# Router tail: PSUM bank placement for the last token tile, split wait before the router matmuls, and a fused tie-break in the routing maximum

A Trainium2 kernel in raw Bass, reviewed for correctness before it was run.

## The reference

~~~python
import math
import jax, jax.numpy as jnp
from jax import lax
import numpy as np
D_MODEL = 1024
BATCH = 1
SEQ = 256
DEPTH = 1
DEC_BATCH = 8
DEC_SEQ = 8
PAST_LEN = 2048
PAGE_SIZE = 128
D_CONF = D_MODEL
CONF_KERNEL = 31
D_SSM = D_MODEL
SSM_HEAD_DIM = 64
SSM_HEADS = D_SSM // SSM_HEAD_DIM
SSM_GROUPS = 2
SSM_HPG = SSM_HEADS // SSM_GROUPS
SSM_STATE = 128
SSM_CONV = 4
SSD_CHUNK = 128
XBC_DIM = D_SSM + 2 * SSM_GROUPS * SSM_STATE
D_MIX = D_CONF + D_SSM
IN_COLS = 2 * D_CONF + D_SSM + XBC_DIM + SSM_HEADS
MOE_GROUPS = 4
EXPERTS_PER_GROUP = 8
N_EXPERTS = MOE_GROUPS * EXPERTS_PER_GROUP
TOP_K_INNER = 2
D_EXPERT = D_MODEL // 2
EPS = 1e-6
kernel_name = 'hymba_conformer_ssd_hmoe_step'
def rmsnorm(x, g):
    xf = x.astype(jnp.float32)
    y = xf * lax.rsqrt(jnp.mean(xf * xf, axis=-1, keepdims=True) + EPS)
    return (y * g.astype(jnp.float32)).astype(x.dtype)
def layernorm(x, g, b):
    xf = x.astype(jnp.float32)
    mu = jnp.mean(xf, axis=-1, keepdims=True)
    xc = xf - mu
    y = xc * lax.rsqrt(jnp.mean(xc * xc, axis=-1, keepdims=True) + EPS)
    return (y * g.astype(jnp.float32) + b.astype(jnp.float32)).astype(x.dtype)
def causal_dwconv(buf, u, w, b):
    full = jnp.concatenate([buf.astype(u.dtype), u], axis=1)
    out = lax.conv_general_dilated(full, w[:, None, :].astype(u.dtype), window_strides=(1,),
                                   padding='VALID', dimension_numbers=('NWC', 'WIO', 'NWC'),
                                   feature_group_count=u.shape[-1])
    new_buf = full[:, full.shape[1] - (w.shape[0] - 1):]
    return out + b.astype(u.dtype), new_buf
def ssd_scan(x, dt, a, b_in, c_in, h0, chunk):
    bt, L = x.shape[0], x.shape[1]
    nc = L // chunk
    f32 = jnp.float32
    def chunked(t):
        return t.astype(f32).reshape((bt, nc, chunk) + t.shape[2:])
    xc, dtc, bc, cc = chunked(x), chunked(dt), chunked(b_in), chunked(c_in)
    acum = jnp.cumsum(dtc * a.astype(f32), axis=2)
    xdt = xc * dtc[..., None]
    causal = jnp.tril(jnp.ones((chunk, chunk), dtype=bool))[None, None, :, :, None, None]
    seg = acum[:, :, :, None] - acum[:, :, None, :]
    decay = jnp.exp(jnp.where(causal, seg, -jnp.inf))
    cb = jnp.einsum('bcign,bcjgn->bcijg', cc, bc)
    y_diag = jnp.einsum('bcijg,bcijgr,bcjgrp->bcigrp', cb, decay, xdt)
    decay_to_end = jnp.exp(acum[:, :, -1:] - acum)
    states = jnp.einsum('bcjgn,bcjgr,bcjgrp->bcgrpn', bc, decay_to_end, xdt)
    chunk_decay = jnp.exp(acum[:, :, -1])
    def step(h, inp):
        s, d = inp
        return d[..., None, None] * h + s, h
    h_last, h_prev = lax.scan(step, h0.astype(f32),
                              (jnp.moveaxis(states, 1, 0), jnp.moveaxis(chunk_decay, 1, 0)))
    h_prev = jnp.moveaxis(h_prev, 0, 1)
    y_off = jnp.einsum('bcign,bcigr,bcgrpn->bcigrp', cc, jnp.exp(acum), h_prev)
    y = (y_diag + y_off).reshape(x.shape)
    return y.astype(x.dtype), h_last.astype(h0.dtype)
def mixer(h, conf_buf, ssm_buf, ssm_h, w_in, conf_dw_w, conf_dw_b, conf_ln_g, conf_ln_b,
          ssm_conv_w, ssm_conv_b, dt_bias, a_log, d_skip, ssm_norm_g, w_out):
    bt, L, _ = h.shape
    proj = jnp.einsum('bld,de->ble', h, w_in.astype(h.dtype))
    i1, i2, i3, i4 = D_CONF, 2 * D_CONF, 2 * D_CONF + D_SSM, 2 * D_CONF + D_SSM + XBC_DIM
    u_a, u_b, z, xbc, dt_raw = proj[..., :i1], proj[..., i1:i2], proj[..., i2:i3], proj[..., i3:i4], proj[..., i4:]
    u = u_a * jax.nn.sigmoid(u_b)
    v, conf_buf_new = causal_dwconv(conf_buf, u, conf_dw_w, conf_dw_b)
    v = jax.nn.silu(layernorm(v, conf_ln_g, conf_ln_b))
    xbc_c, ssm_buf_new = causal_dwconv(ssm_buf, xbc, ssm_conv_w, ssm_conv_b)
    xbc_c = jax.nn.silu(xbc_c)
    xs = xbc_c[..., :D_SSM].reshape(bt, L, SSM_GROUPS, SSM_HPG, SSM_HEAD_DIM)
    bs = xbc_c[..., D_SSM:D_SSM + SSM_GROUPS * SSM_STATE].reshape(bt, L, SSM_GROUPS, SSM_STATE)
    cs = xbc_c[..., D_SSM + SSM_GROUPS * SSM_STATE:].reshape(bt, L, SSM_GROUPS, SSM_STATE)
    dt = jax.nn.softplus(dt_raw.astype(jnp.float32) + dt_bias.astype(jnp.float32))
    dt = dt.reshape(bt, L, SSM_GROUPS, SSM_HPG)
    a = -jnp.exp(a_log.astype(jnp.float32)).reshape(SSM_GROUPS, SSM_HPG)
    h0 = ssm_h.reshape(bt, SSM_GROUPS, SSM_HPG, SSM_HEAD_DIM, SSM_STATE)
    chunk = math.gcd(L, SSD_CHUNK)
    y, h_new = ssd_scan(xs, dt, a, bs, cs, h0, chunk)
    y = y + d_skip.astype(y.dtype).reshape(SSM_GROUPS, SSM_HPG, 1) * xs
    yz = (y.reshape(bt, L, D_SSM) * jax.nn.silu(z)).reshape(bt, L, SSM_GROUPS, D_SSM // SSM_GROUPS)
    yz = rmsnorm(yz, jnp.ones((D_SSM // SSM_GROUPS,), jnp.float32)).reshape(bt, L, D_SSM)
    y_ssm = yz * ssm_norm_g.astype(yz.dtype)
    out = jnp.einsum('ble,ed->bld', jnp.concatenate([v, y_ssm], axis=-1), w_out.astype(h.dtype))
    h_new = h_new.reshape(bt, SSM_HEADS, SSM_HEAD_DIM, SSM_STATE)
    return out, conf_buf_new, ssm_buf_new, h_new
def hier_moe(h, rg_w, rg_b, re_w, re_b, w_gate, w_up, w_down):
    shp = h.shape
    t = h.reshape(-1, shp[-1])
    tf = t.astype(jnp.float32)
    lg = tf @ rg_w.astype(jnp.float32) + rg_b.astype(jnp.float32)
    pg = jax.nn.softmax(lg, axis=-1)
    grp = jnp.argmax(lg, axis=-1)
    g1 = jnp.take_along_axis(pg, grp[:, None], axis=-1)
    le_all = jnp.einsum('td,gde->tge', tf, re_w.astype(jnp.float32)) + re_b.astype(jnp.float32)
    le = jnp.take_along_axis(le_all, grp[:, None, None], axis=1)[:, 0]
    top_v, top_i = lax.top_k(le, TOP_K_INNER)
    g2 = jax.nn.softmax(top_v, axis=-1)
    eid = grp[:, None] * EXPERTS_PER_GROUP + top_i
    combine = jnp.sum(jax.nn.one_hot(eid, N_EXPERTS, dtype=jnp.float32) * (g1 * g2)[..., None], axis=1)
    combine = combine.astype(t.dtype)
    acc = jnp.zeros_like(t)
    for e in range(N_EXPERTS):
        hid = jax.nn.silu(t @ w_gate[e].astype(t.dtype)) * (t @ w_up[e].astype(t.dtype))
        acc = acc + combine[:, e:e + 1] * (hid @ w_down[e].astype(t.dtype))
    return acc.reshape(shp)
def setup_inputs(seed: int = 0) -> dict:
    key = jax.random.key(seed)
    ks = jax.random.split(key, 32)
    n = jax.random.normal
    f = jnp.float32
    dt0 = jnp.exp(jax.random.uniform(ks[10], (DEPTH, SSM_HEADS), f, math.log(1e-3), math.log(1e-1)))
    return {
        'x_prompt': n(ks[0], (BATCH, SEQ, D_MODEL), f),
        'x_sample': n(ks[1], (DEC_BATCH, DEC_SEQ, D_MODEL), f),
        'state_conf_conv': n(ks[2], (DEPTH, DEC_BATCH, CONF_KERNEL - 1, D_CONF), f),
        'state_ssm_conv': n(ks[3], (DEPTH, DEC_BATCH, SSM_CONV - 1, XBC_DIM), f),
        'state_ssm': 0.5 * n(ks[4], (DEPTH, DEC_BATCH, SSM_HEADS, SSM_HEAD_DIM, SSM_STATE), f),
        'ln_mix': 1.0 + 0.02 * n(ks[5], (DEPTH, D_MODEL), f),
        'w_in': n(ks[6], (DEPTH, D_MODEL, IN_COLS), f) * D_MODEL ** -0.5,
        'conf_dw_w': n(ks[7], (DEPTH, CONF_KERNEL, D_CONF), f) * CONF_KERNEL ** -0.5,
        'conf_dw_b': 0.02 * n(ks[8], (DEPTH, D_CONF), f),
        'conf_ln_g': 1.0 + 0.02 * n(ks[9], (DEPTH, D_CONF), f),
        'conf_ln_b': 0.02 * n(ks[11], (DEPTH, D_CONF), f),
        'ssm_conv_w': n(ks[12], (DEPTH, SSM_CONV, XBC_DIM), f) * SSM_CONV ** -0.5,
        'ssm_conv_b': 0.02 * n(ks[13], (DEPTH, XBC_DIM), f),
        'ssm_dt_bias': dt0 + jnp.log(-jnp.expm1(-dt0)),
        'ssm_a_log': jnp.log(jax.random.uniform(ks[14], (DEPTH, SSM_HEADS), f, 1.0, 16.0)),
        'ssm_d': 1.0 + 0.1 * n(ks[15], (DEPTH, SSM_HEADS), f),
        'ssm_norm_g': 1.0 + 0.02 * n(ks[16], (DEPTH, D_SSM), f),
        'w_out': n(ks[17], (DEPTH, D_MIX, D_MODEL), f) * D_MIX ** -0.5,
        'ln_ffn': 1.0 + 0.02 * n(ks[18], (DEPTH, D_MODEL), f),
        'router_group_w': n(ks[19], (DEPTH, D_MODEL, MOE_GROUPS), f) * D_MODEL ** -0.5,
        'router_group_b': 0.01 * n(ks[20], (DEPTH, MOE_GROUPS), f),
        'router_expert_w': n(ks[21], (DEPTH, MOE_GROUPS, D_MODEL, EXPERTS_PER_GROUP), f) * D_MODEL ** -0.5,
        'router_expert_b': 0.01 * n(ks[22], (DEPTH, MOE_GROUPS, EXPERTS_PER_GROUP), f),
        'expert_w_gate': n(ks[23], (DEPTH, N_EXPERTS, D_MODEL, D_EXPERT), f) * D_MODEL ** -0.5,
        'expert_w_up': n(ks[24], (DEPTH, N_EXPERTS, D_MODEL, D_EXPERT), f) * D_MODEL ** -0.5,
        'expert_w_down': n(ks[25], (DEPTH, N_EXPERTS, D_EXPERT, D_MODEL), f) * D_EXPERT ** -0.5,
        'ln_final': 1.0 + 0.02 * n(ks[26], (D_MODEL,), f),
    }
def reference(x_prompt, x_sample, state_conf_conv, state_ssm_conv, state_ssm,
              ln_mix, w_in, conf_dw_w, conf_dw_b, conf_ln_g, conf_ln_b,
              ssm_conv_w, ssm_conv_b, ssm_dt_bias, ssm_a_log, ssm_d, ssm_norm_g, w_out,
              ln_ffn, router_group_w, router_group_b, router_expert_w, router_expert_b,
              expert_w_gate, expert_w_up, expert_w_down, ln_final):
    bp = x_prompt.shape[0]
    xp, xs = x_prompt, x_sample
    pc, ps, ph, sc, ss, sh = [], [], [], [], [], []
    for l in range(DEPTH):
        lw = (w_in[l], conf_dw_w[l], conf_dw_b[l], conf_ln_g[l], conf_ln_b[l],
              ssm_conv_w[l], ssm_conv_b[l], ssm_dt_bias[l], ssm_a_log[l], ssm_d[l], ssm_norm_g[l], w_out[l])
        mw = (router_group_w[l], router_group_b[l], router_expert_w[l], router_expert_b[l],
              expert_w_gate[l], expert_w_up[l], expert_w_down[l])
        zc = jnp.zeros((bp, CONF_KERNEL - 1, D_CONF), xp.dtype)
        zs = jnp.zeros((bp, SSM_CONV - 1, XBC_DIM), xp.dtype)
        zh = jnp.zeros((bp, SSM_HEADS, SSM_HEAD_DIM, SSM_STATE), state_ssm.dtype)
        mp, c1, c2, c3 = mixer(rmsnorm(xp, ln_mix[l]), zc, zs, zh, *lw)
        xp = xp + mp
        xp = xp + hier_moe(rmsnorm(xp, ln_ffn[l]), *mw)
        msm, d1, d2, d3 = mixer(rmsnorm(xs, ln_mix[l]), state_conf_conv[l], state_ssm_conv[l], state_ssm[l], *lw)
        xs = xs + msm
        xs = xs + hier_moe(rmsnorm(xs, ln_ffn[l]), *mw)
        pc.append(c1); ps.append(c2); ph.append(c3)
        sc.append(d1); ss.append(d2); sh.append(d3)
    y_prompt = rmsnorm(xp, ln_final)
    y_sample = rmsnorm(xs, ln_final)
    return (y_prompt, y_sample, jnp.stack(pc), jnp.stack(ps), jnp.stack(ph),
            jnp.stack(sc), jnp.stack(ss), jnp.stack(sh))
_drawn_inputs = setup_inputs
def setup_inputs(seed=0):
    import zlib
    import numpy as np
    out = dict(_drawn_inputs(seed))
    spreads = {}
    factors = {'conf_ln_g': 12.785,
     'conf_ln_b': 12.994,
     'ssm_norm_g': 9.822,
     'router_group_b': 24.202,
     'router_expert_b': 20.039,
     'ln_final': 7.836,
     'ln_ffn': 5.954}
    for name, (base, spread) in spreads.items():
        noise = np.random.default_rng([zlib.crc32(name.encode()), seed]).standard_normal(out[name].shape)
        drawn = base * np.exp(spread * noise) if base else spread * noise
        out[name] = __import__('jax').numpy.asarray(drawn.astype(out[name].dtype))
    for name, factor in factors.items():
        out[name] = (out[name] * factor).astype(out[name].dtype)
    return out
~~~

## The kernel before

This version passed the check below.

Parts that the change does not touch are left out, as marked.

~~~python
from contextlib import ExitStack
import concourse.bass as bass
from concourse import mybir
ALU = mybir.AluOpType
ACT = mybir.ActivationFunctionType
AX = mybir.AxisListType
F32 = mybir.dt.float32
I32 = mybir.dt.int32
P = 128
D = 1024
KD = D // P
TP = 256
NB, TB = 8, 8
TS = NB * TB
T = TP + TS
TILES = [(0, 128), (128, 128), (256, 64)]
NC = D // P
KW = 31
HIST = KW - 1
SW = 4
SH = SW - 1
H, HD, NS, G = 16, 64, 128, 2
XBC = D + 2 * G * NS
XC_N = XBC // P
C_UA, C_UB, C_Z, C_X, C_DT = 0, D, 2 * D, 3 * D, 3 * D + XBC
SEQ_W = HIST + TB
U_W = HIST + TP + NB * SEQ_W
XSEQ_W = SH + TB
X_W = SH + TP + NB * XSEQ_W
EPS = 1e-6
NE, EG, NG = 32, 8, 4
FE = 512
CAP = 64
MAXPASS = T // CAP
NC_POOL = 6
BIG = 8192.0
R = 6
UNIT = 4096
UNITS = ["ub0", "ua0", "ub1", "ua1", "x0", "x1", "x2", "z0", "z1", "o0", "o1", "o2", "o3"]
N_MIX = len(UNITS)
def expert_units():
    units = []
    for i in range(NE // 2):
        units += [(m, 2 * i + j) for j in range(2) for m in range(2)]
        if i:
            units += [(2, 2 * i - 2), (2, 2 * i - 1)]
    return units + [(2, NE - 2), (2, NE - 1)]
EXPERT = expert_units()
E_AT = {unit: j for j, unit in enumerate(EXPERT)}
R_DWB, R_LNG, R_LNB, R_NG, N_PAR = KW, KW + 1, KW + 2, KW + 3, KW + 4
N_SPAR = SW + 1 + NB * SH
STATE_ORDER = [b + NB // 2 * j for b in range(NB // 2) for j in range(2)]
def bank_jobs():
    jobs = [(("xt", r, q), "dve") for r in range(3) for q in range(2)]
    for half in range(2):
        for c0 in (4 * half, 4 * half + 2):
            jobs += [(("in", b, c), "act") for b in "ba" for c in (c0, c0 + 1)]
            if c0 == 0:
                jobs += [(("par",), "act"), (("spar",), "act")]
                jobs += [(("cst", h, q), "act") for h in range(2) for q in range(2)]
        if half == 0:
            jobs += [(("in", "dt", 0), "act")]
        else:
            jobs += [(("dtT",), "act")]
    for c in range(XC_N):
        jobs += [(("in", "x", c), "act")]
        if c == 1:
            jobs += [(("us", q), "act") for q in range(2)]
    def z(c):
        return [(("in", "z", c), "act")]
    def scan_a(r):
        own = [(("xT", r, q), "dve") for q in range(2)] + [(("bc", r), "dve"), (("ac", r), "act")]
        return own + [(("seg", r, q), "act") for q in range(4)]
    jobs += z(0) + z(1)
    jobs += [(("xs", q), "act") for q in range(3)]
    jobs += z(2) + [(("mean4",), "act")] + z(3) + [(("mean",), "dve")] + z(4)
    jobs += scan_a(0)[0:2] + z(5) + scan_a(0)[2:] + z(6) + [(("var4",), "act")] + scan_a(1) + [(("eb", q), "act") for q in range(2)]
    jobs += [(("var",), "act")] + z(7)
    jobs += [((kind, 0, q), "act") for kind in ("yd", "st") for q in range(2)]
    jobs += [(("xT2",), "dve"), (("bc2",), "dve"), (("ac2",), "act"), (("seg2",), "act")]
    jobs += [(("eb2", g), "act") for g in range(G)]
    jobs += [(("hpT", q), "act") for q in range(2)] + [(("st", 1, q), "dve") for q in range(2)]
    jobs += [(("yo", q), "dve") for q in range(2)] + [(("yd", 1, q), "dve") for q in range(2)]
    jobs += [(("yds", g), "dve") for g in range(G)]
    for b in STATE_ORDER:
        jobs += [(("h0T", b, 0), "act"), (("h0T", b, 1), "dve")]
    jobs += [(("yos",), "dve"), (("yoT",), "dve")]
    for c in range(2):
        jobs += [(("sts", c, q), "dve") for q in range(2)]
    jobs += [((name,), "act") for name in ("rms4", "rms14", "rms", "rms1")]
    for c in range(2, NC):
        jobs += [(("sts", c, q), "dve") for q in range(2)]
    jobs += [(("out", 0, q), "dve") for q in range(2)] + [(("out", 1, 0), "dve")]
    jobs += [(("h2", 0, q), "dve") for q in range(2)] + [(("out", 1, 1), "dve")]
    jobs += [(("h2", 1, q), "dve") for q in range(2)] + [(("outs",), "dve")]
    jobs += [(("lg",), "dve")] + [(("h2", 2, q), "dve") for q in range(2)]
    jobs += [(("lg2",), "dve"), (("rank",), "dve"), (("first",), "dve"), (("slots",), "dve")]
    return jobs
JOBS = bank_jobs()
J = {name: n for n, (name, _) in enumerate(JOBS)}
N_CONV = J[("ac", 0)]
OUT_JOBS = [("out", r, q) for r in range(2) for q in range(2)] + [("outs",)]
def bank_table():
    fixed = {("yos",): 2, ("mean",): 3}
    aside = {J[("mean",)]: [("mean",)], J[("h0T", 0, 0)]: [("yos",)], J[("yoT",)]: OUT_JOBS, J[("h2", 0, 0)]: [("lg",)]}
    until = {name: J[name] + 1 for name in (("yos",), ("lg",))}
    until.update({name: len(JOBS) for name in OUT_JOBS})
    until[("mean",)] = J[("seg", 0, 2)]
    banks, prev, last, held, own = [], [], {}, {}, {}
    b = -1
    for n, (name, _) in enumerate(JOBS):
        for wide in aside.get(n, []):
            k = 3 + OUT_JOBS.index(wide) if wide in OUT_JOBS else fixed.get(wide, (b + 1) % 8)
            while held.get(k, 0) > n:
                k = (k + 1) % 8
            own[wide], held[k] = k, until[wide]
            b = k
        if name in own:
            k = own[name]
        else:
            b = (b + 1) % (6 if n < N_CONV else 8)
            while held.get(b, 0) > n:
                b = (b + 1) % 8
            k = b
        banks.append(k)
        prev.append(last.get(k))
        last[k] = n
    return banks, prev
BANK, PREV = bank_table()
def moe_jobs():
    tokens = lambda i: [("tokens", (i, h), "xgt", 2 * i + h + 1) for h in range(2)]
    down = lambda i: [("down", 2 * i + j, "yo", 2 * i + j + 1) for j in range(2)]
    jobs = tokens(0)
    for i in range(NE // 2):
        jobs += [("gate", 2 * i + j, "hid", 2 * i + j + 1) for j in range(2)]
        jobs += tokens(i + 1) if i + 1 < NE // 2 else []
        jobs += down(i - 1) if i else []
        jobs += [("hidden", i, "hidt", i + 1)]
    return jobs + down(NE // 2 - 1)
MOE_JOBS = moe_jobs()
M = {(kind, at): n for n, (kind, at, _, _) in enumerate(MOE_JOBS)}
RANK = {}
for _who in ("act", "dve"):
    for _i, _n in enumerate([n for n, (_, who) in enumerate(JOBS) if who == _who]):
        RANK[_n] = _i
def build(nc, A, O):
    hn_dram = nc.dram_tensor("hn_scratch", (T, D), F32).ap()
    with ExitStack() as ctx:
        def sb(name, shape, dt=F32):
            return ctx.enter_context(nc.sbuf_tensor(name, shape, dt))
        sems = {}
        def S(name):
            if name not in sems:
                sems[name] = ctx.enter_context(nc.semaphore("s_" + name))
            return sems[name]
        bank = [ctx.enter_context(nc.psum_tensor(f"bank{i}", [P, 512], F32)) for i in range(8)]
        ring = sb("ring", [P, R, UNIT])
        xv = sb("x_v_y", [P, 3 * D + 2 * NC * T])
        xtf, vy = xv[:, 0:3 * D], xv[:, 3 * D:]
        xt = xtf.rearrange("p (r d) -> p r d", r=3)
        ra = sb("region_a", [P, NC * U_W + KD * T])
        rb = sb("region_b", [P, XC_N * X_W])
        zz = sb("zz", [P, NC, T])
        xcx = sb("xcx", [P, XC_N * (T + SH + TS)])
        vv, yt = (vy[:, NC * T * i:NC * T * i + NC * T].rearrange("p (c t) -> p c t", c=NC) for i in range(2))
        xc = xcx[:, 0:XC_N * T].rearrange("p (c t) -> p c t", c=XC_N)
        xs = xcx[:, XC_N * T:].rearrange("p (c t) -> p c t", c=XC_N)
        xsf = xcx[:, XC_N * T:]
        flat = lambda t: t[:, :, :].rearrange("p c t -> p (c t)")
        zf, vf, xcf, yf = flat(zz), vy[:, 0:NC * T], xcx[:, 0:XC_N * T], vy[:, NC * T:]
        ident = sb("ident", [P, P])
        masks = sb("masks", [P, 5 * P])
        tri, later, before, ones = (masks[:, P * i:P * i + P] for i in range(4))
        trib, laterb = (masks[:, 4 * P + TS * i:4 * P + TS * i + TS] for i in range(2))
        bmask = sb("bmask", [P, NB])
        bmask4 = sb("bmask4", [P, NB // 2])
        par = sb("par", [P, NC, N_PAR])
        spar = sb("spar", [P, XC_N, SW + 1])
        lnmix = sb("lnmix", [P, KD])
        lnffn = sb("lnffn", [P, KD])
        dtb = sb("dtb", [P, H])
        alog = sb("alog", [P, H])
        dsk = sb("dsk", [P, NC])
        ssq = sb("ssq", [P, 8])
# ... lines 185 to 346 left out
        def _(sp_):
# ... lines 348 to 354 left out
            last = {"ub0": ("in", "b", 3), "ua0": ("in", "a", 3), "ub1": ("in", "b", 7), "ua1": ("in", "a", 7),
                    "x0": ("in", "x", 3), "x1": ("in", "x", 7), "x2": ("in", "x", 11),
                    "z0": ("in", "z", 3), "z1": ("in", "z", 7)}
            col = {"ub": C_UB, "ua": C_UA, "x": C_X, "z": C_Z}
            def slot_free(n):
                if n >= R:
# ... lines 361 to 367 left out
            def load_unit(n):
# ... lines 369 to 371 left out
                else:
                    c0 = col[kind] + 512 * i
                    dst, src = ring[:, n % R, :].rearrange("p (k c) -> p k c", k=KD), w_in[:, :, c0:c0 + 512]
                sp_.dma_start(dst, src).then_inc(ring_in[n % R], 16)
# ... lines 376 to 405 left out
            sp_.dma_start(O["new_ssm_prompt"][0, 0].rearrange("(c h) p n -> (h p) c n", c=NC), hp)\
                .then_inc(S("hp_out"), 16)
            sp_.wait_ge(filled, J[("yos",)] + 1)
            load_unit(n_o0 + 1)
            sp_.wait_ge(S("v_norm"), 1)
# ... lines 411 to 431 left out
            for m in range(4, R):
                slot_free(N_MIX + m)
                load_expert(m + 2)
            sp_.wait_ge(filled, J[("lg2",)] + 1)
            load_expert(n_slot - 3)
            def load_half(j, h, sem):
# ... lines 438 to 484 left out
        def _(pool):
# ... lines 486 to 539 left out
            for c in range(NC):
                gate(c)
                for _ in range({1: 4, 3: 8, 5: 6}.get(c, 0)):
                    tap(k)
                    k += 1
# ... lines 545 to 638 left out
        def _(pe):
# ... lines 640 to 806 left out
            z_tile(3)
            total("mean", lnr)
            z_tile(4)
            scan_x(0)
# ... lines 811 to 854 left out
            pe.wait_ge(S("cm"), 1)
            yos = take(pe, "yos")
            def states_T(b):
                for q in range(2):
                    pt = take(pe, "h0T", b, q)
                    for k in range(4):
                        ins = pe.transpose(pt[:, P * k:P * k + P], h0[4 * q + k][:, b, :], ident[:, :])
                    ins.then_inc(filled, 1)
            for b in STATE_ORDER[0:2]:
                states_T(b)
            for i in range(NB // 2):
                for b in STATE_ORDER[2 * i + 2:2 * i + 4]:
                    states_T(b)
                for g in range(G):
                    for j in range(2):
                        b = STATE_ORDER[2 * i + j]
                        after_read(pe, "h0T", b, g)
                        rows, c0 = TS * g + 32 * j, TS * b + 32 * j
                        ins = pe.matmul(yos[rows:rows + 32, :], cm[:, g, c0:c0 + 32],
                                        h0t[(2 * i + j) % 4][:, 512 * g:512 * g + 512],
                                        start=i == 0, stop=i == NB // 2 - 1)
                ins.then_inc(S("yos_b") if i < NB // 2 - 1 else filled, 1)
            def sample_rows_T():
                after_read(pe, "yos")
                pt = take(pe, "yoT")
                for k in range(4):
                    ins = pe.transpose(pt[:, P * k:P * k + P], yob[:, P * k:P * k + P], ident[:, :])
                ins.then_inc(filled, 1)
            def state_update(c):
                g = c // 4
                pe.wait_ge(S("xw2"), 1)
                pe.wait_ge(S("bm"), 1)
                for q in range(2):
                    rows = slice(TS * g + 32 * q, TS * g + 32 * q + 32)
                    pt = take(pe, "sts", c, q)
                    pe.matmul(pt[:, :].rearrange("p (b n) -> p b n", b=4), xw2[rows, P * (c % 4):P * (c % 4) + P],
                              bm[rows, :, :], start=True, stop=True).then_inc(filled, 1)
            ob = [take(pe, "out", r, q) for r in range(2) for q in range(2)] + [take(pe, "outs")]
            def out_rows(c, r, q):
                w = landed(pe, f"o{c // 4}").rearrange("p (c n) -> p c n", c=4)[:, c % 4, 512 * q:512 * q + 512]
                mix = vv[:, c, toks(r)] if c < NC else yt[:, c - NC, toks(r)]
                dst = ob[2 * r + q][:, :] if r < 2 else ob[4][64 * q:64 * q + 64, :]
                return pe.matmul(dst, mix, w, start=c == 0, stop=c == 2 * NC - 1)
            for c in range(2 * NC - 4):
                if c < NC:
                    pe.wait_ge(S("v_done"), c + 1)
                if c == NC:
                    pe.wait_ge(S("y_done"), 1)
                for r in range(3):
                    for q in range(2):
                        ins = out_rows(c, r, q)
                if c % 4 == 3:
                    ins.then_inc(S("wo_used"), 1)
                if c == 0:
                    sample_rows_T()
                if 1 <= c < 3:
                    state_update(c - 1)
                if c == 2:
                    pe.wait_ge(S("ysq"), 1)
                    chunk_sums("rms4", [sq[:, k, :] for k in range(4)])
                    chunk_sums("rms14", [sq[:, 4 + k, :] for k in range(4)])
                if c == 3:
                    total("rms", rs[:, 0, :])
                    total("rms1", rs[:, 1, :])
                if 4 <= c < NC + 2:
                    state_update(c - 2)
            def last_chunks(r, halves):
                for c in range(2 * NC - 4, 2 * NC):
                    for q in halves:
                        ins = out_rows(c, r, q)
                ins.then_inc(filled, 1)
            def h2_T(r):
                n = TILES[r][1]
                pe.wait_ge(S("x2"), r + 1)
                for q in range(2):
                    pt = take(pe, "h2", r, q)
                    for k in range(4):
                        ins = pe.transpose(pt[:, P * k:P * k + n], xt[0:n, r, 4 * q + k:D:KD], ident[0:n, 0:n])
                    ins.then_inc(filled, 1)
            def logits(pt, r):
                t0, n = TILES[r]
                after_read(pe, "h2", r, 1)
                for k in range(KD):
                    ins = pe.matmul(pt[0:n, 36 * r:36 * r + 36], h2t[:, k, t0:t0 + n], wr[:, k, :],
                                    start=k == 0, stop=k == KD - 1)
                return ins
            for q in range(2):
                last_chunks(0, [q])
            last_chunks(1, [0])
            h2_T(0)
            last_chunks(1, [1])
            pe.wait_ge(S("wr_in"), 16 * 7)
            pt = take(pe, "lg")
            logits(pt, 0)
            h2_T(1)
            last_chunks(2, range(2))
            logits(pt, 1).then_inc(filled, 1)
            h2_T(2)
            logits(take(pe, "lg2"), 2).then_inc(filled, 1)
            def residual(r, halves=range(2)):
                n = TILES[r][1]
                pe.wait_ge(S("x2"), r + 1)
                for q in halves:
                    dst = acc[2 * r + q][:, :] if r < 2 else acc[4][TS * q:TS * q + TS, :]
                    ins = pe.matmul(dst, ident[0:n, 0:n], xt[0:n, r, 512 * q:512 * q + 512], start=True, stop=False)
                return ins
            residual(0)
            residual(1, [0])
            pe.wait_ge(S("chosen"), 1)
            pt = take(pe, "rank")
            def counts(m, r, to, n=1, **st):
                k = TILES[r][1]
                return pe.matmul(pt[:, NE * to:NE * (to + n)].rearrange("p (a e) -> p a e", e=NE), m[0:k, :],
                                 bc(aa[0:k, r:r + 1, :], [k, n, NE]), **st)
            counts(ones, 0, 1, 3, start=True, stop=False)
            counts(before, 0, 0, start=False, stop=False)
            counts(before, 1, 1, start=False, stop=False)
            counts(ones, 1, 2, 2, start=False, stop=False)
            counts(before, 2, 2, start=False, stop=False)
            counts(ones, 2, 3, start=False, stop=True).then_inc(filled, 1)
            residual(2)
            pe.wait_ge(S("first"), 1)
            pt = take(pe, "first")
            for r in range(3):
                n = TILES[r][1]
                ins = pe.matmul(pt[:, 0:1], first[0:n, r, :], tokid[0:n, r:r + 1], start=r == 0, stop=r == 2)
            ins.then_inc(filled, 1)
            residual(1, [1]).then_inc(S("kept"), 1)
            def slot_values(pt):
                for n_, (r, w) in enumerate([(r, w) for r in range(3) for w in range(2)]):
                    n = TILES[r][1]
                    for h in range(2):
                        ins = pe.matmul(pt[CAP * h:CAP * h + CAP, 0:2 * NE], osel[0:n, w, r, :],
                                        val[0:n, w, r, :, :].rearrange("p c e -> p (c e)"),
                                        start=n_ == 0, stop=n_ == 5)
                return ins
            pe.wait_ge(S("osel"), 1)
            slot_values(take(pe, "slots")).then_inc(filled, 1)
            after_read(pe, "first")
            pe.wait_ge(free["act"], len([1 for _, who in JOBS if who == "act"]))
            def tokens_T(i, h):
                to = job_free(pe, "tokens", (i, h))
                for k in range(4):
                    ins = pe.transpose(to[:, P * k:P * k + P], gat[:, 4 * h + k:D:KD], ident[:, :])
                ins.then_inc(S("xg_T"), 1)
            def tokens_T_more():
                for k in range(KD):
                    ins = pe.transpose(b_t[:, CAP * k:CAP * k + CAP], gat[0:CAP, k:D:KD], ident[0:CAP, 0:CAP])
                return ins
            def carry_wait():
                pe.transpose(b_t[:, 0:P], ident[:, :], ident[:, :])
            def gate_up(to, x, wg, wu, first=False):
                for k in range(KD):
                    st = dict(start=k == 0, stop=k == KD - 1)
                    if first and k == 4:
                        pe.wait_ge(S("xgt"), 2)
                    pe.matmul(to[0:CAP, :], x[:, k, :], wg[:, FE * k:FE * k + FE], **st)
                    ins = pe.matmul(to[CAP:P, :], x[:, k, :], wu[:, FE * k:FE * k + FE], **st)
                    if first and k == 3:
# ... lines 1014 to 1046 left out
            PARTS = [(2, 0), (2, 1), (0, 0), (0, 1), (1, 0), (1, 1)]
# ... lines 1048 to 1377 left out
        def _(dve):
# ... lines 1379 to 1383 left out
            tt_ = lambda out, a, b, op: dve.tensor_tensor(out, a, b, op)
            stt = lambda out, a, s_, b, op0, op1: dve.scalar_tensor_tensor(out=out, in0=a, scalar=s_, in1=b,
                                                                           op0=op0, op1=op1)
            def x_scaled(r):
# ... lines 1388 to 1406 left out
            def conv(src, dst, w, bias_row, taps, chunks, ready, sem, step, between=None):
                n = 0
                for c0 in range(0, chunks, 2):
# ... lines 1410 to 1412 left out
                    for k in range(taps):
                        for c in (c0, c0 + 1):
# ... lines 1415 to 1420 left out
                            else:
                                dve.wait_ge(step, n if k == taps - 1 and c > c0 else n - 1)
                                ins = stt(o, v, w[:, c, k:k + 1], acc, ALU.mult, ALU.add)
                            if k < taps - 1:
                                ins.then_inc(step, 1)
# ... lines 1426 to 1429 left out
            def softplus(c0):
                if c0 == 4:
# ... lines 1432 to 1434 left out
                    link(tt_(dtk[:, :, :], dtk[:, :, :], bc(dtb[:, :].unsqueeze(1), [P, 3, H]), ALU.add))
                    stt(sp[:, 0, :], d48, -1.0, d48, ALU.mult, ALU.max).then_inc(S("dt_abs"), 1)
                if c0 != 6:
                    return
# ... lines 1439 to 1445 left out
                for k in (15, 13, 11, 9, 7, 5, 3):
                    link(stt(poly, poly, 1.0 / k, sp[:, 2, :], ALU.add, ALU.mult))
                link(stt(poly, poly, 1.0, sp[:, 1, :], ALU.add, ALU.mult))
                link(dve.tensor_scalar(sp[:, 4, :], d48, 0.0, None, ALU.max))
                link(stt(d48, poly, 2.0, sp[:, 4, :], ALU.mult, ALU.add))
                link(stt(dta[:, :, :], dtk[:, :, :], -1.0, bc(alog[:, :].unsqueeze(1), [P, 3, H]),
                         ALU.mult, ALU.mult))
                for dst, src in ((dtk2, dtk), (dta2, dta)):
# ... lines 1454 to 1461 left out
            conv(xb, xc, spar, SW, SW, XC_N, lambda c: after_read(dve, "in", "x", c), S("xconv"), S("xtap"))
            pt = got(dve, "mean")
            stt(vv[:, :, :], bc(pt[:, 0:T].unsqueeze(1), [P, NC, T]), -1.0 / D, vv[:, :, :], ALU.mult, ALU.add)\
                .then_inc(free["dve"], 1)
            after_read(dve, "mean")
            dve.sem_inc(S("v_mean"), 1)
            c4 = lambda t: t[:, :].rearrange("p (c i) -> p c i", c=4)
# ... lines 1469 to 1508 left out
            for q in range(2):
                pt = got(dve, "st", 1, q)
                for k in range(4):
                    c = 4 * q + k
                    ins = stt(hp[:, c, :], hp[:, c, :], eb[:, c, P - 1:P], pt[:, P * k:P * k + P], ALU.mult, ALU.add)
                ins.then_inc(free["dve"], 1)
            after_read(dve, "st", 1, 1)
# ... lines 1516 to 1527 left out
            for c, b in enumerate(STATE_ORDER):
# ... lines 1529 to 1531 left out
                dve.tensor_copy(h0t[c % 4][:, 512:1024], pt[:, :]).then_inc(free["dve"], 1)
            pt = got(dve, "yos")
            tt_(h8(yob), h8(pt[:, :]), bc(eat.unsqueeze(2), [P, 8, HD]), ALU.mult).then_inc(free["dve"], 1)
            after_read(dve, "yds", 1)
# ... lines 1536 to 1538 left out
            after_read(dve, "yoT")
            def state_update(c):
                for q in range(2):
                    pt = got(dve, "sts", c, q)
                    for k in range(4):
                        b = 4 * q + k
                        v = h0[c][:, b, :]
                        ins = stt(v, v, ebd[:, c, b:b + 1], pt[:, P * k:P * k + P], ALU.mult, ALU.add)
                    ins.then_inc(free["dve"], 1)
                after_read(dve, "sts", c, 1)
                dve.sem_inc(S("h0_new"), 1)
            for c in range(NC):
                ins = stt(yt[:, c, :], xc[:, c, :], dsk[:, c:c + 1], yt[:, c, :], ALU.mult, ALU.add)
            link(ins)
            dve.wait_ge(S("z_done"), 1)
            tt_(yt[:, :, :], yt[:, :, :], zz[:, :, :], ALU.mult).then_inc(S("gated"), 1)
            after_read(dve, "eb2", 1)
            for c in range(2):
                state_update(c)
            for g, name in enumerate(("rms", "rms1")):
                after_read(dve, name)
                link(dve.reciprocal(rs[:, g, :], rs[:, g, :]))
                for k in range(4):
                    c = 4 * g + k
                    ins = stt(yt[:, c, :], yt[:, c, :], par[:, c, R_NG:R_NG + 1], rs[:, g, :], ALU.mult, ALU.mult)
            ins.then_inc(S("y_done"), 1)
            for c in range(2, NC):
                state_update(c)
            dve.wait_ge(S("x_again"), 48)
            def out_add(r, halves):
                for q in halves:
                    pt = got(dve, "out", r, q)
                    v = xt[:, r, 512 * q:512 * q + 512]
                    tt_(v, v, pt[:, :], ALU.add).then_inc(free["dve"], 1)
                if q == 1:
                    after_read(dve, "out", r, 1)
                    dve.sem_inc(S("x2"), 1)
            def out_add_few():
                pt = got(dve, "outs")
                for q in range(2):
                    v = xt[0:TS, 2, 512 * q:512 * q + 512]
                    ins = tt_(v, v, pt[64 * q:64 * q + 64, :], ALU.add)
                ins.then_inc(free["dve"], 1)
                after_read(dve, "outs")
                dve.sem_inc(S("x2"), 1)
            def h2_gain(r):
                n = TILES[r][1]
                for q in range(2):
                    pt = got(dve, "h2", r, q)
                    v = pt[:, :].rearrange("p (k t) -> p k t", k=4)[:, :, 0:n]
                    tt_(h2t[:, 4 * q:4 * q + 4, toks(r)], v,
                        bc(lnffn[:, 4 * q:4 * q + 4].unsqueeze(2), [P, 4, n]), ALU.mult).then_inc(free["dve"], 1)
            def inverse(r):
                dve.wait_ge(S("rt2"), r + 1)
                dve.reciprocal(rst[:, 3 + r:4 + r], rst[:, r:r + 1]).then_inc(S("rinv"), 1)
            def biased(name, tiles):
                pt = got(dve, name)
                for r in tiles:
                    n = TILES[r][1]
                    dve.wait_ge(S("rinv"), r + 1)
                    ins = stt(lg[0:n, r, :], pt[0:n, 36 * r:36 * r + 36], rst[0:n, 3 + r:4 + r], rbias[0:n, :],
                              ALU.mult, ALU.add)
                ins.then_inc(free["dve"], 1)
                after_read(dve, name)
            out_add(0, range(2))
            inverse(0)
            out_add(1, [0])
            h2_gain(0)
            out_add(1, [1])
            link(dve.memset(lg[:, :, :], 0.0))
            inverse(1)
            h2_gain(1)
            dve.wait_ge(S("rconst"), 1)
            out_add_few()
            biased("lg", range(2))
            inverse(2)
            h2_gain(2)
            biased("lg2", [2])
            def col(n):
                return cols[:, n, :]
            def wide(n, w):
                return bc(cols[:, n, :].unsqueeze(2), [P, 3, w])
            def first_max(vals, w, mx, out, desc, tmp_):
                link(dve.tensor_reduce(col(mx), vals, AX.X, ALU.max))
                link(tt_(tmp_, vals, wide(mx, w), ALU.is_equal))
                link(tt_(tmp_, tmp_, bc(desc.unsqueeze(1), [P, 3, w]), ALU.mult))
                link(dve.tensor_reduce(col(M_T), tmp_, AX.X, ALU.max))
                link(tt_(out, tmp_, wide(M_T, w), ALU.is_equal))
            groups = lg[:, :, 0:NG]
            first_max(groups, NG, M_SSUM, og, desc4, t4)
            tt_(sg4, groups, wide(M_SSUM, NG), ALU.subtract).then_inc(S("g_in"), 1)
            by_group = lambda t: t.rearrange("p r (g e) -> p r g e", g=NG)
            of_group = bc(og.unsqueeze(3), [P, 3, NG, EG])
            link(tt_(by_group(t32), by_group(lg[:, :, NG:]), of_group, ALU.mult))
            link(dve.tensor_reduce(le, t32.rearrange("p r (g e) -> p r e g", g=NG), AX.X, ALU.add))
            first_max(le, EG, M_M1, o1, desc8, s8)
            link(stt(le, o1, -3.0e38, le, ALU.mult, ALU.add))
            first_max(le, EG, M_M2, o2, desc8, s8)
            tt_(col(M_D), col(M_M2), col(M_M1), ALU.subtract).then_inc(S("e_in"), 1)
            in_group = lambda t: bc(t.unsqueeze(2), [P, 3, NG, EG])
            link(tt_(s8, o1, o2, ALU.add))
            tt_(by_group(aa), in_group(s8), of_group, ALU.mult).then_inc(S("chosen"), 1)
            for w, oo in enumerate((o1, o2)):
                ins = tt_(by_group(ee[:, w]), in_group(oo), of_group, ALU.mult)
            link(ins)
            places_of = cols[:, M_S1:M_S2 + 1, :]
            dve.tensor_scalar(first_off, aa[:, :, 0:2], -BIG, BIG, ALU.mult, ALU.add).then_inc(S("first_off"), 1)
            pt = got(dve, "rank")
            dve.wait_ge(S("first_off"), 1)
            link(tt_(first_at, r3(pt[:, 0:3 * NE])[:, :, 0:2], first_off, ALU.add))
            tt_(first.rearrange("p u (j s) -> p u j s", j=2), bc(slotno.unsqueeze(1).unsqueeze(1), [P, 3, 2, CAP]),
                bc(first_at.unsqueeze(3), [P, 3, 2, CAP]), ALU.is_equal).then_inc(S("first"), 1)
            dve.tensor_copy(cnt, pt[:, 3 * NE:4 * NE])
            tt_(tee, ee, bc(r3(pt[:, 0:3 * NE]).unsqueeze(1), [P, 2, 3, NE]), ALU.mult).then_inc(free["dve"], 1)
            tt_(val[:, :, :, 0, :], ee, bc(tokid.unsqueeze(1).unsqueeze(3), [P, 2, 3, NE]), ALU.mult)
            dve.wait_ge(S("g_exp"), 1)
            link(dve.tensor_reduce(col(M_G1), sg4, AX.X, ALU.add))
            pt = got(dve, "first")
            dve.tensor_scalar(gpair[:, 0:1], pt[:, 0:1], BIG, None, ALU.add).then_inc(S("idx"), 1)
            link(dve.reciprocal(col(M_G1), col(M_G1)))
            dve.wait_ge(S("e_exp"), 1)
            link(dve.tensor_scalar(col(M_R), col(M_E), 1.0, None, ALU.add))
            link(dve.reciprocal(col(M_R), col(M_R)))
            link(tt_(col(M_W1), col(M_G1), col(M_R), ALU.mult))
            link(tt_(col(M_W2), col(M_W1), col(M_E), ALU.mult))
            tt_(val[:, :, :, 1, :], ee, bc(cols[:, M_W1:M_W2 + 1, :].unsqueeze(3), [P, 2, 3, NE]), ALU.mult)
            after_read(dve, "rank")
            link(dve.tensor_reduce(places_of, tee, AX.X, ALU.add))
            def slot_select():
                return tt_(osel.rearrange("p o u s -> p (o u) s"), bc(slotno.unsqueeze(1), [P, 6, CAP]),
                           bc(places_of.rearrange("p n r -> p (n r)").unsqueeze(2), [P, 6, CAP]), ALU.is_equal)
            slot_select().then_inc(S("osel"), 1)
            dve.wait_ge(S("idx"), 1)
            dve.sem_inc(free["dve"], 1)
            after_read(dve, "first")
            link(dve.tensor_reduce(cols[:, M_T, 0:1], cnt, AX.X, ALU.max))
            dve.tensor_copy(mcount, cols[:, M_T, 0:1]).then_inc(S("count_ready"), 1)
            def slot_indices(pt):
                dve.tensor_scalar(gidx[:, 0:NE], pt[:, 0:NE], BIG, None, ALU.add)
                dve.tensor_scalar(gtok[:, 0:NE], pt[:, 0:NE], BIG, None, ALU.add)
                return dve.tensor_copy(wsl[:, 0:NE], pt[:, NE:2 * NE])
            def pair_values(pt):
                for j in range(2):
                    rows = slice(CAP * j, CAP * j + CAP)
                    dve.tensor_scalar(pair_tok[rows, :], pt[rows, j:NE:2], BIG, None, ALU.add)
                    ins = dve.tensor_copy(pair_w[rows, :], pt[rows, NE + j:2 * NE:2])
                return ins
            def pair_indices(pt):
                for j in range(2):
                    rows = slice(CAP * j, CAP * j + CAP)
                    ins = dve.tensor_scalar(gpair[rows, 1:], pt[rows, 2 + j:NE:2], BIG, None, ALU.add)
                return ins
            pair_indices(got(dve, "slots")).then_inc(S("idx"), 1)
            slot_indices(got(dve, "slots"))
            pair_values(got(dve, "slots")).then_inc(free["dve"], 1)
            def tokens(i, h):
                dve.wait_ge(S("xg_T"), 2 * i + h + 1)
                src = job_bank("tokens", (i, h))
                tt_(xgt[:, 4 * h:4 * h + 4, :], src[:, :].rearrange("p (k s) -> p k s", k=4),
                    bc(lnffn[:, 4 * h:4 * h + 4].unsqueeze(2), [P, 4, P]), ALU.mult).then_inc(S("xgt"), 1)
            def tokens_more():
# ... lines 1700 to 1703 left out
            def places(b, tok, w):
                return dve.tensor_scalar(back[b], tokno, tok, w, ALU.is_equal, ALU.mult)
            for i in range(NE // 2):
                wait(dve, S("hid_T"), i)
# ... lines 1708 to 1757 left out
            def scaled(dst, m, r, gain):
                stt(dst, acc[m][:, :], rst[:, 3 + r:4 + r], gain, ALU.mult, ALU.mult).then_inc(S("y_final"), 1)
            dve.wait_ge(S("gfin_in"), 48)
            for r in range(2):
# ... lines 1762 to 1766 left out
_INS = ["x_prompt", "x_sample", "state_conf_conv", "state_ssm_conv", "state_ssm", "ln_mix", "w_in", "conf_dw_w",
# ... lines 1768 to 1770 left out
_OUTS = [("y_prompt", (1, TP, D)), ("y_sample", (NB, TB, D)), ("new_conf_conv_prompt", (1, 1, HIST, D)),
# ... lines 1772 to 1774 left out
def kernel(**inputs):
# ... lines 1776 to 1780 left out
    for name in _INS:
        a = _np.ascontiguousarray(inputs[name])
        arrays[f"in_{name}"] = a
        ins[name] = nc.dram_tensor(f"in_{name}", a.shape, mybir.dt.from_np(a.dtype), kind="ExternalInput").ap()
    for name, shape in _OUTS:
        outs[name] = nc.dram_tensor(f"out_{name}", shape, F32, kind="ExternalOutput").ap()
# ... lines 1787 to 1790 left out
~~~

## The change

The change shortens the serial stretch around the router. It pins the last tile's two transposes to banks 1 and 2 and its logits to bank 0, so the transposes no longer wait for the earlier logits to be read. The router matmuls start once the first half of the scaled activations is ready, and the vector engine scales tile 2 before taking its reciprocal. In `first_max`, the compare and the tie-break multiply become one `scalar_tensor_tensor` per tile.

~~~diff
--- before.py
+++ after.py
@@ -100,13 +100,16 @@
 J = {name: n for n, (name, _) in enumerate(JOBS)}
 N_CONV = J[("ac", 0)]
 OUT_JOBS = [("out", r, q) for r in range(2) for q in range(2)] + [("outs",)]
 def bank_table():
-    fixed = {("yos",): 2, ("mean",): 3}
+    fixed = {("yos",): 2, ("mean",): 3, ("h2", 2, 0): 1, ("h2", 2, 1): 2, ("lg2",): 0}
     aside = {J[("mean",)]: [("mean",)], J[("h0T", 0, 0)]: [("yos",)], J[("yoT",)]: OUT_JOBS, J[("h2", 0, 0)]: [("lg",)]}
+    for name in (("h2", 2, 0), ("h2", 2, 1), ("lg2",)):
+        aside[J[name]] = [name]
     until = {name: J[name] + 1 for name in (("yos",), ("lg",))}
     until.update({name: len(JOBS) for name in OUT_JOBS})
     until[("mean",)] = J[("seg", 0, 2)]
+    until.update({name: J[name] + 1 for name in aside.get(J[("lg2",)], []) + [("h2", 2, 0), ("h2", 2, 1)]})
     banks, prev, last, held, own = [], [], {}, {}, {}
     b = -1
     for n, (name, _) in enumerate(JOBS):
         for wide in aside.get(n, []):
@@ -932,10 +935,11 @@
                         ins = pe.transpose(pt[:, P * k:P * k + n], xt[0:n, r, 4 * q + k:D:KD], ident[0:n, 0:n])
                     ins.then_inc(filled, 1)
             def logits(pt, r):
                 t0, n = TILES[r]
-                after_read(pe, "h2", r, 1)
                 for k in range(KD):
+                    if k % 4 == 0:
+                        after_read(pe, "h2", r, k // 4)
                     ins = pe.matmul(pt[0:n, 36 * r:36 * r + 36], h2t[:, k, t0:t0 + n], wr[:, k, :],
                                     start=k == 0, stop=k == KD - 1)
                 return ins
             for q in range(2):
@@ -1610,19 +1614,20 @@
             h2_gain(1)
             dve.wait_ge(S("rconst"), 1)
             out_add_few()
             biased("lg", range(2))
+            h2_gain(2)
             inverse(2)
-            h2_gain(2)
             biased("lg2", [2])
             def col(n):
                 return cols[:, n, :]
             def wide(n, w):
                 return bc(cols[:, n, :].unsqueeze(2), [P, 3, w])
             def first_max(vals, w, mx, out, desc, tmp_):
                 link(dve.tensor_reduce(col(mx), vals, AX.X, ALU.max))
-                link(tt_(tmp_, vals, wide(mx, w), ALU.is_equal))
-                link(tt_(tmp_, tmp_, bc(desc.unsqueeze(1), [P, 3, w]), ALU.mult))
+                for r in range(3):
+                    ins = stt(tmp_[:, r, :], vals[:, r, :], col(mx)[:, r:r + 1], desc, ALU.is_equal, ALU.mult)
+                link(ins)
                 link(dve.tensor_reduce(col(M_T), tmp_, AX.X, ALU.max))
                 link(tt_(out, tmp_, wide(M_T, w), ALU.is_equal))
             groups = lg[:, :, 0:NG]
             first_max(groups, NG, M_SSUM, og, desc4, t4)
~~~

## The check

The check is the build for the chip, then a run in the instruction-level simulator with its race detector on. The run must end, and the outputs must be finite and agree with the reference within bounds. The ways it can end:

A. it passes
B. a data race: two accesses to the same memory (SBUF, PSUM or DRAM) that nothing orders, a PSUM bank conflict among them
C. a semaphore race: a wait that different increments can meet, or an increment or clear that is not ordered with a wait and can change what the wait sees
D. deadlock or hang: instructions wait on each other for ever, whether the build finds the cycle, the simulator stops, or the run times out
E. NaN or inf turns up in an output or on the way
F. wrong values: finite, but they differ from the reference by more than the check allows
G. a read of memory that was never written or still holds another tile's data, or an access out of bounds
H. the build refuses the kernel: no space, an operand or instruction that the hardware rules do not allow, or a check of the builder such as low-precision accumulation
I. the chip stops the program with an error

## The review, before the run

**Bank table, worked out.** From `yoT` on, the five output banks 3..7 are held to the end, so the other jobs rotate over 0, 1, 2.
- `("sts", 7, 1)` lands on bank 2, `lg` on 0, and `h2` tiles 0 and 1 on 1, 2, 1, 2.
- Before: `h2 2 0`=0, `h2 2 1`=1, `lg2`=2, `rank`=0, `first`=1, `slots`=2.
- After: `h2 2 0`=1, `h2 2 1`=2, `lg2`=0. Because the loop sets `b = k`, `rank`=1, `first`=2, `slots`=0.

No pinned bank is held at its turn: `lg` is held until `J[lg]+1`, which is not greater than `J[("h2", 2, 0)]`. The new `until` entries exist for all three names.

**Reuse inside the table.** The `prev` list follows the new banks. `h2 2 0` follows `h2 1 0`, `h2 2 1` follows `h2 1 1`, `lg2` follows `lg`, `rank` follows `h2 2 0`, `first` follows `h2 2 1`, and `slots` follows `lg2`. Every predecessor is read by the vector engine in job order, so these reuses are covered if `take` waits on `PREV`.

**Semaphore order.** The PE still fills outs, lg, h2 2 0, h2 2 1, lg2. The vector engine still frees outs, lg, h2 2 0, h2 2 1, lg2. Moving `inverse(2)` moves only `rinv`, and `biased("lg2", [2])` still waits for `rinv` 3. `h2_T(2)` needs `x2` 3 and its banks, not `rinv`, so no cycle appears.

**Split wait in `logits`.** `h2_gain` writes `h2t[:, 4*q:4*q+4]` and frees job `("h2", r, q)`. The matmuls for k=0..3 wait for q=0 and those for k=4..7 for q=1. Each read follows its write.

**`first_max`.** `(vals == mx) * desc` per tile is the same arithmetic. The scalar `col(mx)[:, r:r+1]` is [P,1] and its producer is linked. The three writes are disjoint. Linking only the last matches existing code such as the `ee` loop. All operands start at partition 0. Rows 64..127 of tile 2 are zeroed by `dve.memset(lg[:, :, :], 0.0)`, so no NaN is read.

**Least trusted: the hand-over from the table to the expert phase.** The expert jobs run on the three banks that `acc` does not hold. Before the first of them the PE executes `after_read(pe, "first")` and a wait on the scalar engine's count, and nothing for `slots`. That suited the old layout. With `tokens (0,0)` on bank 0, `tokens (0,1)` on 1 and `gate 0` on 2, the first two met the banks of `rank` and `first`. `gate 0` met `slots`, which is covered because `xgt` is incremented by the vector engine after `pair_values(got(dve, "slots"))`.

The change rotates `slots` to bank 0. If `job_bank` is a plain cycle over banks 0..2, `tokens_T(0, 0)` transposes into bank 0. The vector engine may still be reading it in `pair_indices`, `slot_indices` and `pair_values`.

No other visible order separates the two. The first gather needs only `gpair[:, 0:1]`, which comes from `first` and is signalled by the first `idx` increment. `slot_values` precedes the transposes on the PE, but that orders only the PE's own write. The Trainium skill's PSUM page says a PE write and a vector read on one bank and quadrant are not arbitrated, so this needs a semaphore.

The bodies of `job_bank` and `job_free` are not shown. If they derive the bank from `BANK`, the rotation is harmless. However, the output banks are hard-coded as `3 + OUT_JOBS.index(wide)`, and the module-level code derives no expert bank from `BANK`. A fixed cycle is therefore more likely, and the diff does not touch that guard.

**Chances.** A 36%, B 54%, C 2%, D 2%, E 1%, F 2%, G 1%, H 2%, I 0%.

Forecast: B

## The result

The version failed with a data race.

~~~text
PsumBankConflict: PSUM bank conflict (core 0): PE WRITE(bank0) and the earlier DVE READ(bank0) both use PSUM bank 0, partitions 0-31, and nothing orders them: the earlier instruction is DVE instruction #533 and engine PE is only synchronized with DVE instructions through #524. Two engines may not access one 2048-byte PSUM bank within the same 32-partition quadrant at the same time, reads included and whether or not their bytes overlap (here partitions 0-63 on DVE and 0-127 on PE): the bank is one single-ported RAM per partition and the hardware does not arbitrate. On trn2 the NEFF runs to completion and NRT reports TRAINIUM_NC_ERROR_TYPE_PSUM_COLLISION (NRT_EXEC_COMPLETED_WITH_ERR, code 1004), a colliding read can return corrupted data and a colliding Activation or DVE write is mostly dropped; measured for every pairing of a PE write, an Activation read or write and a DVE read or write in one block, clean across quadrants and across banks. Order the two with a semaphore wait, or put them on different banks. (neuron-cc's scheduler fences such pairs, in a pass concourse does not run; Tile serializes the accesses to each PSUM bank.)
Prior Instruction I-5188 : DVE TensorCopy out=[dt.float32@region_a_set+5796:[[7280, 64], [1, 16]]] in=[dt.float32@bank0_set+32:[[512, 64], [2, 16]]] 
Current Instruction I-2013 :  PE Matmult wait:S[s_gath]>=16 out=[dt.float32@bank0_set:[[512, 128], [1, 128]]] in=[dt.float32@ident_set:[[128, 128], [1, 128]], dt.float32@region_a_set+6141:[[7280, 128], [8, 128]]] start_tensor_calc=True stop_tensor_calc=True is_transpose=True tile_size=(128, 128) tile_position=(0, 0) 
~~~

## The repair

A later version passed the same check. Against the failing version:

~~~diff
--- before.py
+++ after.py
@@ -95,26 +95,27 @@
     jobs += [(("h2", 1, q), "dve") for q in range(2)] + [(("outs",), "dve")]
     jobs += [(("lg",), "dve")] + [(("h2", 2, q), "dve") for q in range(2)]
     jobs += [(("lg2",), "dve"), (("rank",), "dve"), (("first",), "dve"), (("slots",), "dve")]
     return jobs
 JOBS = bank_jobs()
 J = {name: n for n, (name, _) in enumerate(JOBS)}
 N_CONV = J[("ac", 0)]
 OUT_JOBS = [("out", r, q) for r in range(2) for q in range(2)] + [("outs",)]
 def bank_table():
-    fixed = {("yos",): 2, ("mean",): 3, ("h2", 2, 0): 1, ("h2", 2, 1): 2, ("lg2",): 0}
+    fixed = {("yos",): 2, ("mean",): 3, ("h2", 2, 0): 1, ("h2", 2, 1): 2, ("lg2",): 0, ("rank",): 1,
+             ("first",): 0, ("slots",): 2}
     aside = {J[("mean",)]: [("mean",)], J[("h0T", 0, 0)]: [("yos",)], J[("yoT",)]: OUT_JOBS, J[("h2", 0, 0)]: [("lg",)]}
-    for name in (("h2", 2, 0), ("h2", 2, 1), ("lg2",)):
+    for name in (("h2", 2, 0), ("h2", 2, 1), ("lg2",), ("rank",), ("first",), ("slots",)):
         aside[J[name]] = [name]
-    until = {name: J[name] + 1 for name in (("yos",), ("lg",))}
+    until = {name: J[name] + 1 for name in fixed}
+    until[("lg",)] = J[("lg",)] + 1
     until.update({name: len(JOBS) for name in OUT_JOBS})
     until[("mean",)] = J[("seg", 0, 2)]
-    until.update({name: J[name] + 1 for name in aside.get(J[("lg2",)], []) + [("h2", 2, 0), ("h2", 2, 1)]})
     banks, prev, last, held, own = [], [], {}, {}, {}
     b = -1
     for n, (name, _) in enumerate(JOBS):
         for wide in aside.get(n, []):
             k = 3 + OUT_JOBS.index(wide) if wide in OUT_JOBS else fixed.get(wide, (b + 1) % 8)
             while held.get(k, 0) > n:
                 k = (k + 1) % 8
             own[wide], held[k] = k, until[wide]
             b = k
~~~

## Why

**The fault.** `bank_table` sets `b = k` whenever it places a job named in `aside`. The change pins three jobs, `("h2", 2, 0): 1, ("h2", 2, 1): 2, ("lg2",): 0`, and so moves the cursor for the three unpinned jobs behind them.

- Banks 3 to 7 are held for the output jobs until `len(JOBS)`, so only 0, 1 and 2 remain.
- Before the change: `h2 2 0`=0, `h2 2 1`=1, `lg2`=2, `rank`=0, `first`=1, `slots`=2.
- After it, with `b` at 0 after `lg2`: `rank`=1, `first`=2, and `slots` skips the held banks to 0.

The expert phase depends on that layout. After `slot_values(take(pe, "slots"))` the PE executes `after_read(pe, "first")` and a wait for the scalar engine. It does not wait for the vector engine to finish with `slots` before it transposes the first gathered tokens in `tokens_T`.

**How the message arises.** The DVE instruction reads `bank0_set+32`, step 2, 16 elements, 64 partitions. That is `pt[rows, NE + j:2 * NE:2]` with j=0, the `tensor_copy` in `pair_values`, so `slots` is on bank 0. The PE instruction is a transpose of 128 columns with input step 8, `gat[:, 4 * h + k:D:KD]`, into column 0 of bank 0. It waits on `s_gath`.

The instruction numbers agree, if waits and increments are not counted. From `slot_select` the vector engine runs one reduce, one copy, two operations in `pair_indices`, three in `slot_indices`, then a `tensor_scalar` and the reported copy. The copy is nine after `slot_select`, and 533 − 9 = 524, the last instruction the PE is synchronized with. That matches `pe.wait_ge(S("osel"), 1)`. No vector instruction after `slot_select` is known to be finished when the transpose runs, and all the reads of `slots` come after it. In the run the read came first, but nothing forced it to.

The gather does not close the gap. The first `idx` increment, from `gpair[:, 0:1]`, comes from `first` and precedes the `slots` reads.

**The repair.** It pins `("rank",): 1`, `("first",): 0` and `("slots",): 2`, and adds the three names to the `aside` loop so that the pins apply.

- Bank 0, which the reported transpose writes, now last held `first`, the job the existing wait names.
- Bank 1 last held `rank`, whose release precedes that of `first` on `free["dve"]`.
- `slots` is back on bank 2, where it was in the version that passed.

No wait is added. The unordered pair no longer shares a bank, so this is a cure and not a silencing. It does leave the hand-over dependent on the table.

The rewritten `until` lines are bookkeeping: each new entry ends one job after its own. Giving `first` bank 0 and `rank` bank 1 swaps the passing layout. Both are released by the time the wait on `first` is met, so the part that removes the reported conflict is `slots` off bank 0. Pinning only `slots` to 2, or adding `after_read(pe, "slots")` before the transposes, is not run.

The split wait in `logits`, the moved `h2_gain(2)` and the fused compare in `first_max` are unchanged in the passing version, so they are not the cause.

**Not settled.** The bodies of `job_bank` and `job_free` are left out, so the rule by which expert jobs choose banks is known only from the reported bank. For the same reason, the ordering of the first expert write to bank 2 rests on the passing runs and on `xgt` following `pair_values` in the vector engine's code.

## On a chip

Yes, if the two overlap in time: the Trainium skill's PSUM page says such a pair is not arbitrated, ends with status 1004 and can give the reader wrong data, which here would be token indices and weights. By the code, a transpose that ran wholly before the reads would also overwrite the `slots` values. How likely either is on the chip is not shown, since in the simulator the read came first.

## The review in hindsight

The forecast was right, and so were the place and the pair of accesses. The deciding step was to carry the cursor past the pinned jobs ("Because the loop sets `b = k`, `rank`=1, `first`=2, `slots`=0") and then ask what the expert phase waits for: `after_read(pe, "first")` "and nothing for `slots`". It also closed the tempting escape by noting that the first gather needs only `gpair[:, 0:1]`, so the gather's semaphore says nothing about the `slots` reads.

The main inferred link was that the expert jobs cycle over fixed banks independent of `BANK`. The review said so and weighed A at 36% for it. What the first gather needs was inferred too, since the gather's code is left out; the message, which has the PE synchronized only through #524, bears it out. The tool's message confirms the consequence, a token transpose on bank 0, without showing the rule. Its clearance of the split wait, the reordered reciprocal and the fused compare also held, since the passing version keeps them.

## What to carry to other kernels

When a rotating allocator gets pinned entries, recompute the slot of every later entry, because the pins can move the cursor for jobs the change never names. Then check the hand-over to the next phase: a guard that waits for one job's release covers the reads of that job and of jobs released before it on the same counter, and by itself says nothing of jobs released later, whichever bank they use. A wait satisfied by an early result does not cover later reads on the same engine, so find the last instruction that each wait really covers and compare it with the last reader of the reused bank.
